# A change to a kernel

A Trainium2 kernel in raw Bass. Each change is traced through the code before it is run; then its result is given, and at the end why.

## The inputs

From the reference program:

~~~python
D_MODEL = 1024
BATCH = 1
SEQ = 256
DEPTH = 1
ATTN_HEADS = 8
ATTN_HEAD_DIM = 128
ATTN_WIDTH = ATTN_HEADS * ATTN_HEAD_DIM
MOBA_BLOCK = 256
MOBA_TOPK = 3
Q_CHUNK = 128
REL_BUCKETS = 32
REL_MAX_DIST = 128
SSM_EXPAND = 2
SSM_INNER = SSM_EXPAND * D_MODEL
SSM_HEAD_DIM = 64
SSM_HEADS = SSM_INNER // SSM_HEAD_DIM
SSM_GROUPS = 8
SSM_HEADS_PER_GROUP = SSM_HEADS // SSM_GROUPS
SSM_STATE = 128
SSM_CONV = 4
SSM_CHUNK = 256
SSM_CONV_DIM = SSM_INNER + 2 * SSM_GROUPS * SSM_STATE
FFN_HIDDEN = 2816
FFN_RES = 0.5
N_BRANCH = 2
IN_PROJ_DIM = 3 * ATTN_WIDTH + SSM_INNER + SSM_CONV_DIM + SSM_HEADS + N_BRANCH * D_MODEL
N_MOD = 9
RMS_EPS = 1e-6
kernel_name = 'hybrid_moba_ssd_macaron_block'
_drawn_inputs = setup_inputs
def setup_inputs(seed: int = 0) -> dict:
    key = jax.random.key(seed)
    ks = jax.random.split(key, 26)
    f32 = jnp.float32
    Ld = DEPTH
    nrm = lambda k, shape, s: jax.random.normal(k, shape, f32) * s
    gain = lambda k, shape: 1.0 + 0.05 * jax.random.normal(k, shape, f32)
    dt0 = jnp.exp(jax.random.uniform(ks[13], (Ld, SSM_HEADS), f32, math.log(1e-3), math.log(1e-1)))
    return {
        'x': nrm(ks[0], (BATCH, SEQ, D_MODEL), 1.0),
        'c': nrm(ks[1], (BATCH, D_MODEL), 1.0),
        'w_ada': nrm(ks[2], (Ld, D_MODEL, N_MOD * D_MODEL), 0.5 * D_MODEL ** -0.5),
        'b_ada': nrm(ks[3], (Ld, N_MOD * D_MODEL), 0.02),
        'ffn1_norm_pre': gain(ks[4], (Ld, D_MODEL)),
        'ffn1_w_in': nrm(ks[5], (Ld, D_MODEL, 2 * FFN_HIDDEN), D_MODEL ** -0.5),
        'ffn1_w_out': nrm(ks[6], (Ld, FFN_HIDDEN, D_MODEL), FFN_HIDDEN ** -0.5),
        'ffn1_norm_post': gain(ks[7], (Ld, D_MODEL)),
        'mix_norm_pre': gain(ks[8], (Ld, D_MODEL)),
        'w_in_mix': nrm(ks[9], (Ld, D_MODEL, IN_PROJ_DIM), D_MODEL ** -0.5),
        'rel_bias': nrm(ks[10], (REL_BUCKETS, ATTN_HEADS), 0.5),
        'conv_w': nrm(ks[11], (Ld, SSM_CONV, SSM_CONV_DIM), SSM_CONV ** -0.5),
        'conv_b': nrm(ks[12], (Ld, SSM_CONV_DIM), 0.01),
        'dt_bias': dt0 + jnp.log(-jnp.expm1(-dt0)),
        'a_log': jnp.log(jax.random.uniform(ks[14], (Ld, SSM_HEADS), f32, 1.0, 16.0)),
        'd_skip': gain(ks[15], (Ld, SSM_HEADS)),
        'ssm_norm_w': gain(ks[16], (Ld, SSM_INNER)),
        'proj_a': nrm(ks[17], (Ld, ATTN_WIDTH, D_MODEL), ATTN_WIDTH ** -0.5),
        'proj_b': nrm(ks[18], (Ld, SSM_INNER, D_MODEL), SSM_INNER ** -0.5),
        'w_out_mix': nrm(ks[19], (Ld, D_MODEL, D_MODEL), D_MODEL ** -0.5),
        'mix_norm_post': gain(ks[20], (Ld, D_MODEL)),
        'ffn2_norm_pre': gain(ks[21], (Ld, D_MODEL)),
        'ffn2_w_in': nrm(ks[22], (Ld, D_MODEL, 2 * FFN_HIDDEN), D_MODEL ** -0.5),
        'ffn2_w_out': nrm(ks[23], (Ld, FFN_HIDDEN, D_MODEL), FFN_HIDDEN ** -0.5),
        'ffn2_norm_post': gain(ks[24], (Ld, D_MODEL)),
    }
def setup_inputs(seed=0):
    import zlib
    import numpy as np
    out = dict(_drawn_inputs(seed))
    spreads = {}
    factors = {'ffn1_norm_pre': 5.079,
     'ffn1_norm_post': 7.493,
     'conv_b': 8.0,
     'd_skip': 8.0,
     'ssm_norm_w': 3.954,
     'mix_norm_post': 3.851,
     'ffn2_norm_pre': 5.58,
     'ffn2_norm_post': 8.0,
     'rel_bias': 3.508}
    for name, (base, spread) in spreads.items():
        noise = np.random.default_rng([zlib.crc32(name.encode()), seed]).standard_normal(out[name].shape)
        drawn = base * np.exp(spread * noise) if base else spread * noise
        out[name] = __import__('jax').numpy.asarray(drawn.astype(out[name].dtype))
    for name, factor in factors.items():
        out[name] = (out[name] * factor).astype(out[name].dtype)
    return out
~~~

## The kernel

This version passes the check below. Parts that the changes do not touch are left out, as marked.

~~~python
from contextlib import ExitStack
import numpy as np
import concourse.bass as bass
from concourse import mybir
ALU = mybir.AluOpType
ACT = mybir.ActivationFunctionType
F32 = mybir.dt.float32
F32R = mybir.dt.float32r
AX_X = mybir.AxisListType.X
P = 128
T = 256
D = 1024
KT = D // P
H = 8
HID = 2816
INNER = 2048
SH = 32
G = 8
HG = SH // G
HP = INNER // SH
TAPS = 4
# ... lines 22 to 24 left out
MODS = 9
# ... lines 26 to 29 left out
COL_C = COL_B + G * P
COL_DT = COL_C + G * P
COL_GA = COL_DT + SH
COL_GB = COL_GA + D
SH1, SC1, G1, SHM, SCM, GM, SH2, SC2, G2 = range(MODS)
PAIRS = HID // (2 * P)
# ... lines 36 to 39 left out
U_QKV = U_F1OUT + PAIRS
# ... lines 41 to 44 left out
U_GB = U_PB + 8
U_WO = U_GB + 4
U_F2IN = U_WO + 4
U_F2OUT = U_F2IN + 2 * PAIRS
UNITS = U_F2OUT + PAIRS
def build(nc, x, c, w_ada, b_ada, norms, ffn_in, ffn_out, w_in_mix, rel_bias, conv_w, conv_b,
          dt_bias, a_log, d_skip, ssm_norm_w, proj_a, proj_b, w_out_mix,
          k_ident, k_flip, k_mask, k_onehot, k_causal, bias_rows, out):
    with ExitStack() as ctx:
        def sb(name, shape, dt=F32):
            return ctx.enter_context(nc.sbuf_tensor(name, shape, dt))
        def sem(name):
            return ctx.enter_context(nc.semaphore(name))
        ps = ctx.enter_context(nc.psum_tensor("ps", [P, 8, 512], F32))
# ... lines 59 to 65 left out
        hT = sb("hT", [P, KT, T])
        work = sb("work", [P, KT, T])
        ada_ring = sb("ada_ring", [P, 2, 2048])
        ada_acc = sb("ada_acc", [P, D])
        scratch = sb("scratch", [P, 5632])
        ident = sb("ident", [P, P])
        flip = sb("flip", [P, P])
        mask = sb("mask", [P, 384])
        ones = sb("ones", [P, P])
        ones_d = sb("ones_d", [P, P])
        ones_g = sb("ones_g", [P, P])
        par1 = sb("par1", [P, P])
        par2 = sb("par2", [P, TAPS, 32])
        par3 = sb("par3", [P, 48])
        cs = sb("cs", [P, KT])
# ... lines 81 to 83 left out
        rms = sb("rms", [P, T])
        dtw = sb("dtw", [P, KT, SH])
        dtw_parts = sb("dtw_parts", [P, 2, KT, SH], F32R)
        dtw_high, dtw_low = dtw_parts[:, 0], dtw_parts[:, 1]
        dtb = sb("dtb", [P, SH])
        aexp = sb("aexp", [P, SH])
        dskip = sb("dskip", [P, INNER // P])
# ... lines 91 to 98 left out
        eps = sb("eps", [P, 1])
        rel_tab = sb("rel_tab", [BUCKETS, H])
        par = scratch[:, 4096:4480].rearrange("p (r n) -> p r n", r=3)
# ... lines 102 to 112 left out
        conv = scratch[:, 0:1024].rearrange("p (c t) -> p c t", c=4)
        ssm_z = scratch[:, 1024:1536]
        yg = scratch[:, 1536:2048].rearrange("p (c t) -> p c t", c=2)
        decay = scratch[:, 2048:3584].rearrange("p (h t) -> p h t", h=HG)
        cbm = scratch[:, 3584:3968]
# ... lines 118 to 127 stand in the diff
            sem("hankel_loaded"), sem("toep_turned"), sem("toep_ready"))
        par_turned, par_copied, cs_ready = sem("par_turned"), sem("par_copied"), sem("cs_ready")
        x_turned, x_copied = sem("x_turned"), sem("x_copied")
        ada_loaded = [sem(f"ada_loaded{i}") for i in range(4)]
        ada_used, ada_ready, ada_summed, mod_ready = (
            sem("ada_used"), sem("ada_ready"), sem("ada_summed"), sem("mod_ready"))
        ada_step = sem("ada_step")
        squared, mean_done, root_ready, rms_ready = sem("squared"), sem("mean_done"), sem("root_ready"), sem("rms_ready")
        term_ready, h_ready = sem("term_ready"), sem("h_ready")
        scaled, u_hi, u_lo = sem("scaled"), sem("u_hi"), sem("u_lo")
        silu_done, s_done, s_hi, s_lo = sem("silu_done"), sem("s_done"), sem("s_hi"), sem("s_lo")
        dtw_hi, dtw_lo, dt_done, dt_in, dt_act, dt_ready = (
            sem("dtw_hi"), sem("dtw_lo"), sem("dt_done"), sem("dt_in"), sem("dt_act"), sem("dt_ready"))
        cum_done, cum_copied, cum_turned, cum_hi, cum_lo = (
            sem("cum_done"), sem("cum_copied"), sem("cum_turned"), sem("cum_hi"), sem("cum_lo"))
        q_copied, k_copied, v_copied = sem("q_copied"), sem("k_copied"), sem("v_copied")
        scores_done, softmax_step, max_ready, exp_done, probs_ready = (
            sem("scores_done"), sem("softmax_step"), sem("max_ready"), sem("exp_done"), sem("probs_ready"))
        probs_turned, probsT_ready, v_ready, pv_done, o_hi, o_lo = (
            sem("probs_turned"), sem("probsT_ready"), sem("v_ready"), sem("pv_done"), sem("o_hi"), sem("o_lo"))
# ... lines 148 to 159 left out
        out_turned, out_copied, stored = sem("out_turned"), sem("out_copied"), sem("stored")
# ... lines 161 to 167 left out
        def _(sp):
            def load(n, parts, i=0, step=0):
                if n >= RAW:
                    sp.wait_ge(low_ready, 2 * (n - RAW) + 2 + 2 * step * i)
                for dst, src in parts:
                    sp.dma_start(dst, src).then_inc(raw_loaded[n % RAW], 16)
            def halves(n):
                return [raw[:, n % RAW, g * 1024:(g + 1) * 1024] for g in range(2)]
            def col_unit(n, w, at, i=0, step=0):
                load(n, [(dst.rearrange("p (k n) -> p k n", k=4),
                          w[512 * g:512 * g + 512, bass.ds(at, 256)].rearrange("(k p) n -> p k n", p=P))
                         for g, dst in enumerate(halves(n))], i, step)
# ... lines 180 to 198 stand in the diff
                with sp.Fori(0, (PAIRS - 2) // 3) as i:
                    for p in range(2, 5):
                        pair(p, i)
                with sp.Fori(0, PAIRS // 3) as i:
# ... lines 203 to 220 left out
            for u in range(4):
                row_unit(U_PA + u, proj_a[0], 256 * u)
            for u in range(8):
                row_unit(U_PB + u, proj_b[0], 256 * u)
            for u in range(4):
                col_unit(U_GB + u, w_in_mix[0], COL_GB + 256 * u)
# ... lines 227 to 237 stand in the diff
            pool.memset(ones[:], 1.0).then_inc(ones_set, 1)
            pool.memset(ones_d[:], 1.0 / D).then_inc(ones_set, 1)
            pool.memset(ones_g[:], HG ** -1 * HP ** -1).then_inc(ones_set, 1)
# ... lines 241 to 262 stand in the diff
                pool.dma_start(dst.rearrange("p (k n) -> p k n", k=2), ada_src(j // 4, j % 4)).then_inc(
                    ada_loaded[j % 4], 16)
            def ada_loads(first, end):
                with pool.Fori(first, end) as ch:
                    for j in range(4):
# ... lines 268 to 274 stand in the diff
            with pool.Fori(1, G) as g:
                pool.wait_ge(ssd_cum, g)
# ... lines 277 to 282 stand in the diff
                if n >= UNITS:
                    return
                act.wait_ge(raw_loaded[n % RAW], 32 * (n // RAW + 1) + 32 * (step // RAW) * i)
                for g in range(2):
                    if 2 * n + g >= GR:
                        act.wait_ge(used, split_count(n, g, i, step) - GR)
                    nc.scalar.activation(w_high[:, granule(n, g), :], raw[:, n % RAW, g * 1024:(g + 1) * 1024],
                                         ACT.Copy).then_inc(high_ready, 1)
# ... lines 291 to 298 stand in the diff
                                     ACT.Copy).then_inc(x_copied, 1)
            for b in range(4):
                act.wait_ge(x_copied, 4)
# ... lines 302 to 335 stand in the diff
                                         silu_a[:, p % 3, :].rearrange("p (k t) -> p k t", k=2),
                                         ACT.Copy).then_inc(s_hi, 1)
# ... lines 338 to 343 left out
                                             ACT.Copy).then_inc(toep_ready, 1)
                pair(1)
# ... lines 346 to 351 stand in the diff
                            split(u_out + u + 3, i, 3)
                    for u in range(PAIRS // 3 * 3, PAIRS):
                        split(u_out + u + 3)
                else:
                    with act.Fori(0, (PAIRS - 3) // 3) as i:
                        for u in range(3):
                            split(u_out + u + 3, i, 3)
                    for u in range((PAIRS - 3) // 3 * 3, PAIRS):
                        split(u_out + u + 3)
            def dt_chain():
# ... lines 362 to 364 left out
                nc.scalar.activation(dts[:, 2], dts[:, 1], ACT.Exp, scale=-1.0).then_inc(dt_act, 1)
                nc.scalar.activation(aexp[:], aexp[:], ACT.Exp).then_inc(dt_act, 1)
                act.wait_ge(dt_act, 3)
                nc.scalar.activation(dts[:, 3], dts[:, 2], ACT.Ln, bias=1.0).then_inc(dt_act, 1)
# ... lines 369 to 375 left out
            def attention(i, first):
# ... lines 377 to 382 left out
                nc.scalar.activation(qT, ps[:, 0, :].rearrange("p (h q) -> p h q", h=2), ACT.Copy,
                                     scale=float(P) ** -0.5).then_inc(q_copied, 1)
# ... lines 385 to 404 left out
            def decays(g):
                act.wait_ge(ssd_cum, g + 1)
                for j in range(HG):
                    run = ps[:, 5 + j // 2, 256 * (j % 2):256 * (j % 2) + 256]
                    nc.scalar.activation(decay[:, j, 0:256], run, ACT.Relu, scale=-1.0,
                                         bias=cum[:, 0, bass.ds(HG * g + j, 1)])
                    ins = nc.scalar.activation(decay[:, j, 256:384], run[:, 128:256], ACT.Relu, scale=-1.0,
                                               bias=cum[:, 1, bass.ds(HG * g + j, 1)])
# ... lines 413 to 415 left out
            def tap(bank, j, tile):
                nc.scalar.activation(conv[:, j, :], ps[:, bank, 256 * (j % 2):256 * (j % 2) + 256], ACT.Identity,
                                     scale=par2[:, TAPS - 1, tile], bias=par3[:, tile]).then_inc(tap_done, 1)
# ... lines 419 to 429 left out
            def ssm(g, first):
# ... lines 431 to 446 left out
                nc.scalar.activation(conv[:, 0:2, :], conv[:, 0:2, :], ACT.Silu).then_inc(conv_silu, 1)
# ... lines 448 to 452 left out
                act.wait_ge(used, 2 * n + 4 + 6 * r)
# ... lines 454 to 456 left out
                nc.scalar.activation(conv[:, 2:4, :], conv[:, 2:4, :], ACT.Silu).then_inc(conv_silu, 1)
                if not first:
                    g_sqrt(g - 1)
# ... lines 460 to 466 stand in the diff
            shift(0)
            split(1)
            split(2)
            act.wait_ge(small_loaded, 10 * 16)
            nc.scalar.activation(dtw_high, dtw[:], ACT.Copy).then_inc(dtw_hi, 1)
            act.wait_ge(bias_stored, 16)
            act.wait_ge(ada_used, 8)
            act.dma_start(hankel, bass.AP(bias_rows.tensor, 0, [[1, P], [384, H], [1, T]])).then_inc(hankel_loaded, 16)
# ... lines 475 to 485 left out
            for u in range(4):
# ... lines 487 to 492 left out
                act.wait_ge(used, 2 * (U_GA + u) + 2)
# ... lines 494 to 498 left out
            for u in range(4):
                split(U_GB + u + 3)
                act.wait_ge(used, 2 * (U_GB + u) + 2)
                if u >= 2:
                    act.wait_ge(gate_b_used, u - 1)
                nc.scalar.activation(gate_b[:, u % 2, :], ps[:, u % 2, :], ACT.Sigmoid).then_inc(gate_b_done, 1)
                act.wait_ge(mixed_b, u + 1)
                nc.scalar.activation(in_high[:, 2 * u:2 * u + 2, :], work[:, 2 * u:2 * u + 2, :],
# ... lines 507 to 519 stand in the diff
            step = [0]
            def after(ins):
                step[0] += 1
                ins.then_inc(own, 1)
                dve.wait_ge(own, step[0])
            def split(n, i=0, step=0):
                if n >= UNITS:
                    return
                for g in range(2):
                    dve.wait_ge(high_ready, split_count(n, g, i, step))
                    dve.tensor_tensor(w_low[:, granule(n, g), :], raw[:, n % RAW, g * 1024:(g + 1) * 1024],
                                      w_high[:, granule(n, g), :].bitcast(F32), ALU.subtract).then_inc(low_ready, 1)
            def ada_unit(ch, j, i=0):
# ... lines 533 to 537 left out
                src = ada_ring[:, slot, :] if slot < 2 else scratch[:, (slot - 2) * 2048:(slot - 1) * 2048]
# ... lines 539 to 554 left out
            def ada_take(ch, bank, i=0):
                dve.wait_ge(ada_summed, ch + 1 + i)
                dve.tensor_tensor(mod[:, bass.ds(ch + i, 1), :].rearrange("p a k -> p (a k)"), ps[:, bank, 0:KT],
                                  par1[:, bass.ds(KT + KT * ch + KT * i, KT)], ALU.add).then_inc(mod_ready, 1)
            def gain(m):
                return par1[:, 80 + 8 * m:88 + 8 * m]
            def make_scale_in(f):
                dve.wait_ge(mod_ready, 3 * f + 2)
                after(dve.scalar_tensor_tensor(out=scale_in[:, f, :], in0=mod[:, 3 * f + 1, :], scalar=1.0,
                                               in1=gain(2 * f), op0=ALU.add, op1=ALU.mult))
            def make_scale_out(f):
                dve.wait_ge(mod_ready, 3 * f + 3)
# ... lines 567 to 578 stand in the diff
                                             in1=u_high[:, k, :].bitcast(F32), op0=ALU.add,
                                             op1=ALU.subtract).then_inc(u_lo, 1)
                for k in range(KT):
                    dve.scalar_tensor_tensor(out=work[:, k, :], in0=hT[:, k, :], scalar=scale_in[:, f, k:k + 1],
                                             in1=rms[:], op0=ALU.mult, op1=ALU.mult).then_inc(scaled, 1)
                    if k >= 2:
# ... lines 585 to 604 stand in the diff
                    dve.tensor_tensor(silu_a[:, p % 3, :], silu_a[:, p % 3, :], ps[:, 2 * (p % 3) + 1, :],
                                      ALU.mult).then_inc(s_done, 1)
                def low(p, i=0):
                    dve.wait_ge(s_hi, PAIRS * f + p + 1 + 3 * i)
# ... lines 609 to 633 left out
                        low(p, i)
                end = PAIRS // 3 * 3 if f == 0 else (PAIRS - 3) // 3 * 3
                with dve.Fori(0, end // 3) as i:
                    for u in range(3):
                        split(u_out + u + 3, i, 3)
                for u in range(end, PAIRS):
                    split(u_out + u + 3)
            def turn_copy(i):
                dve.wait_ge(probs_turned, i + 1)
                dve.tensor_copy(v_tok, ps[:, 7, :].rearrange("p (h s d) -> p h s d", h=2, s=2)).then_inc(v_ready, 1)
# ... lines 644 to 647 left out
            def dt_chain():
                dve.wait_ge(dt_done, 1)
                dve.tensor_tensor(dts[:, 0], ps[:, 3, 0:2 * SH].rearrange("p (s h) -> p s h", s=2),
                                  dtb[:].unsqueeze(1).to_broadcast([P, 2, SH]), ALU.add).then_inc(dt_in, 1)
# ... lines 652 to 738 left out
            def ssm(g, first):
# ... lines 740 to 760 left out
                dve.tensor_tensor(cbm, ps[:, 3, 0:384], mask[:], ALU.mult).then_inc(cbm_ready, 1)
                if not first:
                    dve.wait_ge(g_lo, g)
                for q in range(2):
                    ins = dve.tensor_scalar(yg[:, q, :], conv[:, q, :], dskip[:, bass.ds(2 * g + q, 1)], None,
# ... lines 766 to 790 stand in the diff
            ada_take(GM, 0)
# ... lines 792 to 798 stand in the diff
                attention(i, False)
# ... lines 800 to 813 left out
            for b in range(4):
                dve.wait_ge(used, 2 * U_PB)
# ... lines 816 to 832 left out
            for u in range(4):
# ... lines 834 to 838 left out
                dve.tensor_tensor(work[:, 2 * u:2 * u + 2, :], work[:, 2 * u:2 * u + 2, :],
                                  gate_b[:, u % 2, :].rearrange("p (k t) -> p k t", k=2),
                                  ALU.add).then_inc(mixed_b, 1)
# ... lines 842 to 845 left out
            ada_take(G2, 1)
# ... lines 847 to 875 stand in the diff
                        at = slice(P * m, P * m + P)
                        ins = three(ps[:, bank + m // 2, T * (m % 2):T * (m % 2) + T],
                                    w_high[:, granule(n, g), at], w_low[:, granule(n, g), at],
# ... lines 879 to 891 stand in the diff
                    ins = pe.matmul(ps[:, bank, k:k + 1], ada_acc[:, P * k:P * k + P], ones[:, 0:1],
                                    start=True, stop=True)
                ins.then_inc(ada_summed, 1)
            def ffn(f, u_in, u_out):
# ... lines 896 to 907 stand in the diff
                    pe.wait_ge(mod_ready, SC1 + 1)
                    pe.wait_ge(par_copied, 3)
                    pe.wait_ge(bias_copied, 1)
                    for b in range(4):
                        ins = pe.matmul(ps[:, 4 + b, :], flip[:], hankel[:, 2 * b:2 * b + 2, :], start=True, stop=True)
# ... lines 913 to 921 left out
                pe.wait_ge(s_done, PAIRS * f + PAIRS - 2)
                if f == 0:
                    pe.wait_ge(mod_ready, GM)
                out_unit(0)
# ... lines 926 to 934 stand in the diff
                pe.wait_ge(k_copied, i + 1)
# ... lines 936 to 950 left out
            def values(i):
                pe.wait_ge(probsT_ready, i + 1)
                pe.wait_ge(v_ready, i + 1)
                for h in range(2):
                    pe.matmul(ps[:, 7, T * h + P:T * h + T], v_tok[:, h, 1, :], probsT[:, h, 256:384],
                              start=True, stop=False, skip_group_check=True)
                    ins = pe.matmul(ps[:, 7, T * h:T * h + T], v_tok[:, h, 0, :], probsT[:, h, 0:256],
                                    start=False, stop=True, skip_group_check=True)
                ins.then_inc(pv_done, 1)
            def attention(i, first):
# ... lines 961 to 967 stand in the diff
                        for k in range(KT):
                            at = slice(s * P, s * P + P)
                            dst = ps[:, 3, SH * s:SH * s + SH]
                            pe.matmul(dst, u_high[:, k, at], dtw_high[:, k, :], start=(k == 0), stop=False,
                                      skip_group_check=True)
                            pe.matmul(dst, u_high[:, k, at], dtw_low[:, k, :], start=False, stop=False,
                                      skip_group_check=True)
                            ins = pe.matmul(dst, u_low[:, k, at], dtw_high[:, k, :], start=False, stop=(k == KT - 1),
                                            skip_group_check=True)
# ... lines 977 to 982 left out
                if first:
# ... lines 984 to 986 left out
                    pe.matmul(ps[:, 3, 3 * SH:4 * SH], ones[:], da[:, 0, :], start=True, stop=False,
                              skip_group_check=True)
                    pe.matmul(ps[:, 3, 3 * SH:4 * SH], mask[:, 0:P], da[:, 1, :], start=False, stop=True,
                              skip_group_check=True).then_inc(cum_done, 1)
# ... lines 991 to 1003 left out
            def stage_in(g):
# ... lines 1005 to 1013 left out
                for j in range(HG):
                    dst = ps[:, 5 + j // 2, T * (j % 2):T * (j % 2) + T]
# ... lines 1016 to 1018 left out
            def stage_y(g):
                pe.wait_ge(w_ready, g + 1)
                pe.wait_ge(xdt_ready, g + 1)
                for j in range(HG):
                    half, at = 64 * (j % 2), T * (j // 2)
# ... lines 1024 to 1034 left out
            def ssm(g, first):
# ... lines 1036 to 1057 left out
                else:
                    pe.wait_ge(g_rms, g)
                    pe.wait_ge(xdt_ready, g)
                    pe.wait_ge(seg_done, g)
# ... lines 1062 to 1069 stand in the diff
                for s in range(2):
                    at = T * (k % 2) + P * s
                    ins = pe.transpose(ps[:, k // 2, at:at + P], x_tok[:, s, k * P:k * P + P], ident[:])
# ... lines 1073 to 1093 stand in the diff
            ssm(0, True)
            with pe.Fori(1, G) as g:
# ... lines 1096 to 1125 left out
            for u in range(4):
                if u == 0:
                    pe.wait_ge(mod_ready, SC2 + 1)
                if u >= 2:
                    pe.wait_ge(gate_b_done, u - 1)
                col_unit(U_GB + u, u % 2)
# ... lines 1132 to 1154 stand in the diff
def constants():
    m = np.arange(384)
    rel = (T - 1) - m
# ... lines 1158 to 1188 left out
~~~

## The check

Each version is built for the chip and then run in the instruction-level simulator with its race detector on. The run must end, and the outputs must be finite and agree with the reference within bounds. A version can fail by a data race, a semaphore race, a deadlock, NaN or inf, wrong values, a read of memory that it has not written, or a refusal by the build. The simulator fills memory that was never written with NaN and refuses most reads of bytes that still belong to an earlier tile.

## Change 1, to the kernel above

~~~diff
--- before.py
+++ after.py
@@ -118,10 +118,12 @@
         xdt = scratch[:, 4096:4608].rearrange("p (s h d) -> p s h d", s=2, h=HG)
         gsq = scratch[:, 4608:5120].rearrange("p (c t) -> p c t", c=2)
         rms_g = scratch[:, 5120:5376]
+        out_tok = scratch[:, 0:2048].rearrange("p (b s d) -> p b s d", b=4, s=2)
         gate_b = scratch[:, 0:1024].rearrange("p (r n) -> p r n", r=2)
         raw_loaded = [sem(f"raw_loaded{i}") for i in range(RAW)]
         high_ready, low_ready, used = sem("high_ready"), sem("low_ready"), sem("used")
         const_loaded, par_loaded, x_loaded = sem("const_loaded"), sem("par_loaded"), sem("x_loaded")
+        c_loaded, c_turned, part_done = sem("c_loaded"), sem("c_turned"), sem("part_done")
         small_loaded, ones_set = sem("small_loaded"), sem("ones_set")
         onehot_loaded, bias_made, bias_copied, bias_stored, hankel_loaded, toep_turned, toep_ready = (
             sem("onehot_loaded"), sem("bias_made"), sem("bias_copied"), sem("bias_stored"),
@@ -180,19 +182,35 @@
             def row_unit(n, w, at, i=0, step=0):
                 load(n, [(dst, w[bass.ds(at + P * g, P), :]) for g, dst in enumerate(halves(n))], i, step)
             with nc.allow_non_contiguous_dma(reason="small"):
-                sp.dma_start(par[0:8, 0, :], c.rearrange("a (r n) -> (a r) n", n=P)).then_inc(par_loaded, 16)
+                sp.dma_start(ident[:], k_ident).then_inc(const_loaded, 16)
+                sp.dma_start(par[0:8, 0, :], c.rearrange("a (r n) -> (a r) n", n=P)).then_inc(c_loaded, 16)
+                sp.dma_start(work[:].rearrange("p k t -> p (k t)").rearrange("p (s d) -> p s d", s=2),
+                             x[0].rearrange("(s p) d -> p s d", p=P)).then_inc(x_loaded, 16)
                 sp.dma_start(par[8:80, 0, :], b_ada.rearrange("a (r n) -> (a r) n", n=P)).then_inc(par_loaded, 16)
                 for m, g in enumerate(norms):
                     sp.dma_start(par[80 + 8 * m:88 + 8 * m, 0, :],
                                  g.rearrange("a (r n) -> (a r) n", n=P)).then_inc(par_loaded, 16)
-                sp.dma_start(ident[:], k_ident).then_inc(const_loaded, 16)
-                sp.dma_start(work[:].rearrange("p k t -> p (k t)").rearrange("p (s d) -> p s d", s=2),
-                             x[0].rearrange("(s p) d -> p s d", p=P)).then_inc(x_loaded, 16)
-            sp.wait_ge(ada_loaded[3], 16)
+            sp.wait_ge(ada_loaded[0], 32)
+            def small_loads():
+                with nc.allow_non_contiguous_dma(reason="small"):
+                    for dst, src in (
+                            (par[:, 1, :], conv_w[0].rearrange("t (r n) -> (t r) n", n=P)),
+                            (par[0:32, 2, :], conv_b.rearrange("a (r n) -> (a r) n", n=P)),
+                            (par[32:48, 2, :], ssm_norm_w.rearrange("a (r n) -> (a r) n", n=P)),
+                            (flip[:], k_flip),
+                            (mask[:], k_mask),
+                            (dtw[:], w_in_mix[0][:, COL_DT:COL_DT + SH].rearrange("(k p) n -> p k n", p=P)),
+                            (dtb[:], dt_bias.partition_broadcast(P)),
+                            (aexp[:], a_log.partition_broadcast(P)),
+                            (dskip[0:HP, :], d_skip[0].rearrange("(r s) -> s r", s=2)[0:1, :].partition_broadcast(HP)),
+                            (dskip[HP:P, :], d_skip[0].rearrange("(r s) -> s r", s=2)[1:2, :].partition_broadcast(HP))):
+                        sp.dma_start(dst, src).then_inc(small_loaded, 16)
             def ffn(f, u_in, u_out):
                 w_in, w_out = ffn_in[f], ffn_out[f]
                 def pair(p, i=0):
                     col_unit(u_in + 2 * p, w_in, 256 * p + 768 * i, i, 6)
+                    if f == 0 and p == 0:
+                        small_loads()
                     col_unit(u_in + 2 * p + 1, w_in, HID + 256 * p + 768 * i, i, 6)
                 pair(0)
                 pair(1)
@@ -227,11 +245,11 @@
             for u in range(4):
                 row_unit(U_WO + u, w_out_mix[0], 256 * u)
             ffn(1, U_F2IN, U_F2OUT)
-            for s in range(2):
-                sp.wait_ge(out_copied, 2 * s + 2)
-                sp.dma_start(out[0, s * P:(s + 1) * P, :],
-                             work[:].rearrange("p k t -> p (k t)")[:, s * D:(s + 1) * D]).then_inc(stored, 16)
-            sp.wait_ge(stored, 32)
+            for b in range(4):
+                sp.wait_ge(out_copied, b + 1)
+                sp.dma_start(out[0, :, 256 * b:256 * b + 256].rearrange("(s p) d -> p s d", p=P),
+                             out_tok[:, b]).then_inc(stored, 16)
+            sp.wait_ge(stored, 4 * 16)
         @block.gpsimd
         def _(pool):
             pool.memset(eps[:], EPS).then_inc(ones_set, 1)
@@ -241,22 +259,6 @@
             def ada_src(chunk, k2):
                 return w_ada[0][k2 * 256:(k2 + 1) * 256, bass.ds(chunk * D, D)].rearrange("(k p) n -> p k n", p=P)
             for j in range(8):
-                if j == 4:
-                    with nc.allow_non_contiguous_dma(reason="small"):
-                        pool.dma_start(par[:, 1, :], conv_w[0].rearrange("t (r n) -> (t r) n", n=P)).then_inc(small_loaded, 16)
-                        pool.dma_start(par[0:32, 2, :], conv_b.rearrange("a (r n) -> (a r) n", n=P)).then_inc(small_loaded, 16)
-                        pool.dma_start(par[32:48, 2, :],
-                                       ssm_norm_w.rearrange("a (r n) -> (a r) n", n=P)).then_inc(small_loaded, 16)
-                        pool.dma_start(flip[:], k_flip).then_inc(small_loaded, 16)
-                        pool.dma_start(mask[:], k_mask).then_inc(small_loaded, 16)
-                        pool.dma_start(dtw[:], w_in_mix[0][:, COL_DT:COL_DT + SH].rearrange("(k p) n -> p k n", p=P)
-                                       ).then_inc(small_loaded, 16)
-                        pool.dma_start(dtb[:], dt_bias.partition_broadcast(P)).then_inc(small_loaded, 16)
-                        pool.dma_start(aexp[:], a_log.partition_broadcast(P)).then_inc(small_loaded, 16)
-                        for half in range(2):
-                            pool.dma_start(dskip[half * 64:half * 64 + 64, :],
-                                           d_skip[0].rearrange("(r s) -> s r", s=2)[half:half + 1, :].partition_broadcast(64)
-                                           ).then_inc(small_loaded, 16)
                 if j >= 4:
                     pool.wait_ge(ada_used, j - 3)
                 dst = ada_ring[:, j % 4, :] if j % 4 < 2 else scratch[:, (j % 4 - 2) * 2048:(j % 4 - 1) * 2048]
@@ -268,7 +270,13 @@
                         pool.wait_ge(ada_used, 4 * ch + j - 1)
                         pool.dma_start(ada_ring[:, j % 2, :].rearrange("p (k n) -> p k n", k=2),
                                        ada_src(ch, j)).then_inc(ada_loaded[j % 2], 16)
+            def add_part(f):
+                for b in range(4):
+                    pool.wait_ge(term_ready, KT * f + 2 * b + 2)
+                    pool.tensor_tensor(hT[:, 2 * b:2 * b + 2, :], hT[:, 2 * b:2 * b + 2, :],
+                                       work[:, 2 * b:2 * b + 2, :], ALU.add).then_inc(h_ready, 1)
             ada_loads(G1, SH2)
+            add_part(0)
             pool.wait_ge(const_loaded, 16)
             pool.wait_ge(dt_done, 1)
             pool.tensor_copy(sel, ident[0:SH, 0:HG].unsqueeze(2).to_broadcast([SH, HG, P])).then_inc(sel_ready, 1)
@@ -277,6 +285,8 @@
                 pool.tensor_copy(sel, ident[0:SH, bass.ds(HG * g, HG)].unsqueeze(2).to_broadcast([SH, HG, P])
                                  ).then_inc(sel_ready, 1)
             ada_loads(SH2, MODS)
+            add_part(1)
+            add_part(2)
         @block.scalar
         def _(act):
             def split(n, i=0, step=0):
@@ -291,8 +301,8 @@
             act.dma_start(rel_tab[:], rel_bias).then_inc(onehot_loaded, 16)
             act.dma_start(onehot, k_onehot).then_inc(onehot_loaded, 16)
             act.dma_start(causal, k_causal).then_inc(onehot_loaded, 16)
-            act.wait_ge(par_copied, 1)
-            nc.scalar.activation(cs[:], par1[:, 0:KT], ACT.Silu).then_inc(cs_ready, 1)
+            act.wait_ge(c_turned, 1)
+            nc.scalar.activation(cs[:], ps[:, 4, 0:KT], ACT.Silu).then_inc(cs_ready, 1)
             for b in range(4):
                 act.wait_ge(x_turned, b + 1)
                 nc.scalar.activation(hT[:, 2 * b:2 * b + 2, :], ps[:, b, :].rearrange("p (k t) -> p k t", k=2),
@@ -302,34 +312,43 @@
                 act.wait_ge(x_turned, 4)
                 nc.scalar.activation(work[:, 2 * b:2 * b + 2, :], hT[:, 2 * b:2 * b + 2, :],
                                      ACT.Square).then_inc(squared, 1)
-            def root(m, bank):
+            def exp_table():
+                nc.scalar.preload_act_table_set("natural_log_exp_and_others")
+            def inverse_root(m, bank):
                 act.wait_ge(mean_done, m + 1)
-                nc.scalar.activation(rms[:], ps[:, bank, 0:T], ACT.Sqrt, bias=eps[:]).then_inc(root_ready, 1)
+                nc.scalar.activation(rms[:], ps[:, bank, 0:T], ACT.Ln, bias=eps[:]).then_inc(root_ready, 1)
+                act.wait_ge(root_ready, m + 1)
+                nc.scalar.activation(rms[:], rms[:], ACT.Exp, scale=-0.5).then_inc(rms_ready, 1)
             def shift(f):
                 for k in range(KT):
                     act.wait_ge(scaled, KT * f + k + 1)
                     nc.scalar.activation(u_high[:, k, :], work[:, k, :], ACT.Identity,
                                          bias=mod[:, 3 * f, k:k + 1]).then_inc(u_hi, 1)
             def after_part(f, bank, last=False):
-                act.wait_ge(used, 2 * (U_QKV, U_F2IN, UNITS)[f])
                 for b in range(4):
+                    if b < 3:
+                        act.wait_ge(part_done, 3 * f + b + 1)
+                    else:
+                        act.wait_ge(used, 2 * (U_QKV, U_F2IN, UNITS)[f])
                     nc.scalar.activation(work[:, 2 * b:2 * b + 2, :],
                                          ps[:, bank + b, :].rearrange("p (k t) -> p k t", k=2),
                                          ACT.Square).then_inc(squared, 1)
-                root(2 * f + 1, 0)
+                inverse_root(2 * f + 1, 0)
                 if last:
                     return
                 for b in range(4):
                     act.wait_ge(h_ready, 4 * f + b + 1)
                     nc.scalar.activation(work[:, 2 * b:2 * b + 2, :], hT[:, 2 * b:2 * b + 2, :],
                                          ACT.Square).then_inc(squared, 1)
-                root(2 * f + 2, 1)
+                inverse_root(2 * f + 2, 1)
             def ffn(f, u_in, u_out):
                 def pair(p, i=0):
                     n = u_in + 2 * p
                     split(n + 3, i, 6)
                     split(n + 4, i, 6)
                     act.wait_ge(used, 2 * n + 4 + 12 * i)
+                    if f == 0 and p == 0:
+                        act.wait_ge(par_turned, 3)
                     nc.scalar.activation(silu_a[:, p % 3, :], ps[:, 2 * (p % 3), :], ACT.Silu).then_inc(silu_done, 1)
                     act.wait_ge(s_done, PAIRS * f + p + 1 + 3 * i)
                     nc.scalar.activation(in_high[:, bass.ds(2 * p + 6 * i, 2), :],
@@ -346,6 +365,7 @@
                 with act.Fori(0, (PAIRS - 2) // 3) as i:
                     for p in range(2, 5):
                         pair(p, i)
+                exp_table()
                 if f == 0:
                     with act.Fori(0, PAIRS // 3) as i:
                         for u in range(3):
@@ -460,7 +480,8 @@
                     g_split(g - 1)
                 split(n + 5, r, 3)
                 act.wait_ge(used, 2 * n + 6 + 6 * r)
-            root(0, 6)
+            exp_table()
+            inverse_root(0, 6)
             act.wait_ge(bias_copied, 1)
             act.dma_start(bias_rows, causal).then_inc(bias_stored, 16)
             split(0)
@@ -507,13 +528,14 @@
                                      ACT.Copy).then_inc(m_hi, 1)
             for n in range(U_WO, U_F2IN):
                 split(n + 3)
+            exp_table()
             after_part(1, 2)
             shift(2)
             ffn(1, U_F2IN, U_F2OUT)
             after_part(2, 4, last=True)
             for b in range(4):
                 act.wait_ge(out_turned, b + 1)
-                nc.scalar.activation(work[:].rearrange("p k t -> p (k t)")[:, b * 512:(b + 1) * 512], ps[:, b, :],
+                nc.scalar.activation(out_tok[:, b], ps[:, b, :].rearrange("p (s d) -> p s d", s=2),
                                      ACT.Copy).then_inc(out_copied, 1)
         @block.vector
         def _(dve):
@@ -567,12 +589,8 @@
                 after(dve.scalar_tensor_tensor(out=scale_out[:, f, :], in0=mod[:, 3 * f + 2, :],
                                                scalar=1.0 if f == 1 else 0.5, in1=gain(2 * f + 1),
                                                op0=ALU.mult, op1=ALU.mult))
-            def make_rms(m):
-                dve.wait_ge(root_ready, m + 1)
-                dve.reciprocal(rms[:], rms[:]).then_inc(rms_ready, 1)
-                dve.wait_ge(rms_ready, m + 1)
             def in_norm(f):
-                make_rms(2 * f)
+                dve.wait_ge(rms_ready, 2 * f + 1)
                 def low(k):
                     dve.wait_ge(u_hi, KT * f + k + 1)
                     dve.scalar_tensor_tensor(out=u_low[:, k, :], in0=work[:, k, :], scalar=mod[:, 3 * f, k:k + 1],
@@ -585,20 +603,13 @@
                         low(k - 2)
                 low(KT - 2)
                 low(KT - 1)
-            def after_part(f, bank):
-                make_rms(2 * f + 1)
-                def add(b):
-                    dve.wait_ge(term_ready, KT * f + 2 * b + 2)
-                    dve.tensor_tensor(hT[:, 2 * b:2 * b + 2, :], hT[:, 2 * b:2 * b + 2, :],
-                                      work[:, 2 * b:2 * b + 2, :], ALU.add).then_inc(h_ready, 1)
+            def scale_part(f, bank):
+                dve.wait_ge(rms_ready, 2 * f + 2)
                 for k in range(KT):
                     dve.scalar_tensor_tensor(out=work[:, k, :],
                                              in0=ps[:, bank + k // 2, T * (k % 2):T * (k % 2) + T],
                                              scalar=scale_out[:, f, k:k + 1], in1=rms[:], op0=ALU.mult,
                                              op1=ALU.mult).then_inc(term_ready, 1)
-                    if k % 2 == 0 and k >= 2:
-                        add(k // 2 - 1)
-                add(3)
             def ffn(f, u_in, u_out):
                 def gate(p, i=0):
                     dve.wait_ge(silu_done, PAIRS * f + p + 1 + 3 * i)
@@ -766,25 +777,27 @@
                                             ALU.mult)
                 ins.then_inc(skip_ready, 1)
                 dve.wait_ge(skip_ready, g + 1)
-            dve.wait_ge(par_turned, 1)
-            dve.tensor_copy(par1[:], ps[:, 4, 0:P]).then_inc(par_copied, 1)
             dve.wait_ge(cs_ready, 1)
             for j in range(4):
                 ada_unit(SH1, j)
-            ada_take(SH1, 7)
+            dve.wait_ge(par_turned, 1)
+            dve.tensor_copy(par1[:], ps[:, 4, 0:P]).then_inc(par_copied, 1)
             dve.wait_ge(bias_made, 1)
             dve.tensor_tensor(causal, causal, ps[0:H, 5, 0:384], ALU.add).then_inc(bias_copied, 1)
+            dve.wait_ge(par_copied, 1)
+            ada_take(SH1, 7)
             for j in range(4):
+                if j == 3:
+                    split(0)
                 ada_unit(SC1, j)
             ada_take(SC1, 7)
             make_scale_in(0)
-            split(0)
             in_norm(0)
             split(1)
-            split(2)
             dve.wait_ge(par_turned, 3)
             dve.tensor_copy(par2[:].rearrange("p t r -> p (t r)"), ps[:, 4, P:2 * P]).then_inc(par_copied, 1)
             dve.tensor_copy(par3[:], ps[:, 4, 2 * P:2 * P + 48]).then_inc(par_copied, 1)
+            split(2)
             dve.wait_ge(dtw_hi, 1)
             dve.tensor_tensor(dtw_low, dtw[:], dtw_high.bitcast(F32), ALU.subtract).then_inc(dtw_lo, 1)
             ffn(0, U_F1IN, U_F1OUT)
@@ -792,7 +805,7 @@
             make_scale_out(0)
             make_scale_in(1)
             make_scale_out(1)
-            after_part(0, 4)
+            scale_part(0, 4)
             in_norm(1)
             attention(0, True)
             with dve.Fori(1, H // 2) as i:
@@ -847,29 +860,31 @@
             make_scale_out(2)
             for n in range(U_WO, U_F2IN):
                 split(n + 3)
-            after_part(1, 2)
+            scale_part(1, 2)
             in_norm(2)
             ffn(1, U_F2IN, U_F2OUT)
-            after_part(2, 4)
+            scale_part(2, 4)
         @block.tensor
         def _(pe):
             def three(out, k_high, k_low, x_high, x_low, start, stop):
                 pe.matmul(out, k_high, x_high, start=start, stop=False, skip_group_check=True)
                 pe.matmul(out, k_high, x_low, start=False, stop=False, skip_group_check=True)
                 return pe.matmul(out, k_low, x_high, start=False, stop=stop, skip_group_check=True)
-            def col_unit(n, bank, i=0, step=0):
+            def col_unit(n, bank, i=0, step=0, fresh=None):
                 for g in range(2):
                     pe.wait_ge(low_ready, split_count(n, g, i, step))
                     wh = w_high[:, granule(n, g), :].rearrange("p (k n) -> p k n", k=4)
                     wl = w_low[:, granule(n, g), :].rearrange("p (k n) -> p k n", k=4)
                     for k in range(4):
+                        kt = 4 * g + k
+                        if fresh is not None:
+                            pe.wait_ge(u_lo, fresh + kt + 1)
                         for c2 in range(2):
-                            kt = 4 * g + k
                             ins = three(ps[:, bank, T * c2:T * c2 + T], wh[:, k, P * c2:P * c2 + P],
                                         wl[:, k, P * c2:P * c2 + P], u_high[:, kt, :], u_low[:, kt, :],
                                         kt == 0 and c2 == 0, kt == KT - 1)
                     ins.then_inc(used, 1)
-            def row_unit(n, bank, kt, first, last, i=0, step=0):
+            def row_unit(n, bank, kt, first, last, i=0, step=0, norm=None):
                 for g in range(2):
                     pe.wait_ge(low_ready, split_count(n, g, i, step))
                     for m in range(8):
@@ -879,13 +894,21 @@
                                     in_high[:, bass.ds(kt + g, 1), :].rearrange("p a t -> p (a t)"),
                                     in_low[:, bass.ds(kt + g, 1), :].rearrange("p a t -> p (a t)"),
                                     first and g == 0 and m % 2 == 0, last and g == 1)
+                        if norm is not None and g == 1 and m in (1, 3, 5):
+                            ins.then_inc(part_done, 1)
+                        if norm is not None and g == 1 and m in (3, 5):
+                            mean_part(2 * norm + 1, 0, m // 2 - 1)
                     ins.then_inc(used, 1)
-            def mean(m, bank):
-                for k in range(KT):
-                    if k % 2 == 0:
-                        pe.wait_ge(squared, 4 * m + k // 2 + 1)
-                    ins = pe.matmul(ps[:, bank, 0:T], ones_d[:], work[:, k, :], start=(k == 0), stop=(k == KT - 1))
-                ins.then_inc(mean_done, 1)
+            def mean_part(m, bank, b):
+                pe.wait_ge(squared, 4 * m + b + 1)
+                for k in (2 * b, 2 * b + 1):
+                    ins = pe.matmul(ps[:, bank, 0:T], ones_d[:], work[:, k, :], start=(k == 0), stop=(k == KT - 1),
+                                    skip_group_check=True)
+                if b == 3:
+                    ins.then_inc(mean_done, 1)
+            def mean(m, bank, first=0):
+                for b in range(first, 4):
+                    mean_part(m, bank, b)
             def ada_sum(ch, bank, i=0):
                 pe.wait_ge(ada_ready, ch + 1 + i)
                 for k in range(KT):
@@ -896,12 +919,16 @@
                 def pair(p, i=0):
                     if p >= 2:
                         pe.wait_ge(s_done, PAIRS * f + p - 1 + 3 * i)
-                    col_unit(u_in + 2 * p, 2 * (p % 3), i, 6)
+                    col_unit(u_in + 2 * p, 2 * (p % 3), i, 6, KT * (0, 2)[f] if p == 0 else None)
+                    if f == 0 and p == 0:
+                        pe.wait_ge(small_loaded, 10 * 16)
+                        pe.transpose(ps[:, 4, P:2 * P], par[:, 1, :], ident[:]).then_inc(par_turned, 1)
+                        pe.transpose(ps[:, 4, 2 * P:2 * P + 48], par[0:48, 2, :], ident[0:48, 0:48]).then_inc(par_turned, 1)
                     col_unit(u_in + 2 * p + 1, 2 * (p % 3) + 1, i, 6)
                 def out_unit(u, i=0):
                     pe.wait_ge(s_lo, PAIRS * f + u + 1 + 3 * i)
-                    row_unit(u_out + u, 4, 2 * u + 6 * i, u == 0, u == PAIRS - 1, i, 3)
-                pe.wait_ge(u_lo, KT * (0, 2)[f] + KT)
+                    row_unit(u_out + u, 4, 2 * u + 6 * i, u == 0, u == PAIRS - 1, i, 3,
+                             norm=(0, 2)[f] if u == PAIRS - 1 else None)
                 pair(0)
                 if f == 0:
                     pe.wait_ge(hankel_loaded, 16)
@@ -926,9 +953,13 @@
                 if f == 0:
                     pe.wait_ge(s_done, PAIRS - 1)
                     ada_sum(GM, 0)
+                else:
+                    pe.wait_ge(s_done, 2 * PAIRS)
                 with pe.Fori(0, (PAIRS - 2) // 3) as i:
                     for u in range(1, 4):
                         out_unit(u, i)
+                if f == 0:
+                    pe.wait_ge(mod_ready, GM + 1)
                 out_unit(PAIRS - 1)
             def scores(i):
                 pe.wait_ge(q_copied, i + 1)
@@ -961,7 +992,7 @@
                 n, r = U_QKV, (0 if first else i)
                 if not first:
                     pe.wait_ge(q_copied, i)
-                col_unit(n, 0, r, 3)
+                col_unit(n, 0, r, 3, KT if first else None)
                 if first:
                     pe.wait_ge(dtw_lo, 1)
                     for s in range(2):
@@ -1062,8 +1093,8 @@
                     pe.wait_ge(y_skip, g)
                 stage_in(g)
             pe.wait_ge(const_loaded, 16)
-            pe.wait_ge(par_loaded, 8 * 16)
-            pe.transpose(ps[:, 4, 0:P], par[:, 0, :], ident[:]).then_inc(par_turned, 1)
+            pe.wait_ge(c_loaded, 16)
+            pe.transpose(ps[:, 4, 0:KT], par[0:KT, 0, :], ident[0:KT, 0:KT]).then_inc(c_turned, 1)
             pe.wait_ge(x_loaded, 16)
             x_tok = work[:].rearrange("p k t -> p (k t)").rearrange("p (s d) -> p s d", s=2)
             for k in range(KT):
@@ -1073,21 +1104,18 @@
                 if k % 2 == 1:
                     ins.then_inc(x_turned, 1)
             pe.wait_ge(ones_set, 4)
-            mean(0, 6)
             pe.wait_ge(onehot_loaded, 3 * 16)
             pe.matmul(ps[0:H, 5, 0:384], rel_tab[:], onehot, start=True, stop=True).then_inc(bias_made, 1)
+            pe.wait_ge(par_loaded, 7 * 16)
+            pe.wait_ge(cs_ready, 1)
+            pe.transpose(ps[:, 4, 0:P], par[:, 0, :], ident[:]).then_inc(par_turned, 1)
+            mean(0, 6)
             ada_sum(SH1, 7)
-            pe.wait_ge(small_loaded, 10 * 16)
-            pe.wait_ge(par_copied, 1)
-            pe.transpose(ps[:, 4, P:2 * P], par[:, 1, :], ident[:]).then_inc(par_turned, 1)
-            pe.transpose(ps[:, 4, 2 * P:2 * P + 48], par[0:48, 2, :], ident[0:48, 0:48]).then_inc(par_turned, 1)
             pe.wait_ge(mod_ready, 1)
             ada_sum(SC1, 7)
             ffn(0, U_F1IN, U_F1OUT)
-            pe.wait_ge(mod_ready, GM + 1)
-            mean(1, 0)
+            mean(1, 0, 2)
             mean(2, 1)
-            pe.wait_ge(u_lo, 2 * KT)
             attention(0, True)
             with pe.Fori(1, H // 2) as i:
                 attention(i, False)
@@ -1132,23 +1160,23 @@
             pe.wait_ge(gate_b_used, 2)
             for u in range(4):
                 pe.wait_ge(m_lo, u + 1)
-                row_unit(U_WO + u, 2, 2 * u, u == 0, u == 3)
+                row_unit(U_WO + u, 2, 2 * u, u == 0, u == 3, norm=1 if u == 3 else None)
                 if u == 0:
                     pe.wait_ge(gate_b_done, 4)
                     ada_sum(G2, 1)
-            mean(3, 0)
+            mean(3, 0, 2)
             pe.wait_ge(mod_ready, MODS)
             mean(4, 1)
             ffn(1, U_F2IN, U_F2OUT)
-            mean(5, 0)
+            mean(5, 0, 2)
             pe.wait_ge(rms_ready, 6)
-            for s in range(2):
-                for b in range(2):
-                    for k in range(4):
-                        kt = 4 * b + k
-                        pe.wait_ge(h_ready, 8 + kt // 2 + 1)
-                        ins = pe.transpose(ps[:, 2 * s + b, P * k:P * k + P], hT[:, kt, s * P:s * P + P], ident[:])
-                    ins.then_inc(out_turned, 1)
+            for b in range(4):
+                pe.wait_ge(h_ready, 8 + b + 1)
+                for k in range(2):
+                    for s in range(2):
+                        ins = pe.transpose(ps[:, b, T * s + P * k:T * s + P * k + P],
+                                           hT[:, 2 * b + k, s * P:s * P + P], ident[:])
+                ins.then_inc(out_turned, 1)
 _INS = ['x', 'c', 'w_ada', 'b_ada', 'ffn1_norm_pre', 'ffn1_w_in', 'ffn1_w_out', 'ffn1_norm_post', 'mix_norm_pre',
         'w_in_mix', 'rel_bias', 'conv_w', 'conv_b', 'dt_bias', 'a_log', 'd_skip', 'ssm_norm_w', 'proj_a', 'proj_b',
         'w_out_mix', 'mix_norm_post', 'ffn2_norm_pre', 'ffn2_w_in', 'ffn2_w_out', 'ffn2_norm_post']
~~~

### Trace

1. Hunks in order.
 - Names: `out_tok` = scratch[0:2048]; semaphores `c_loaded`, `c_turned`, `part_done`.
 - SP: ident first, `c` on `c_loaded`, then x, b_ada and norms on `par_loaded`. The wait becomes `ada_loaded[0] >= 32`. `small_loads()` moves from the Pool queue to SP, inside pair 0 of ffn 0. The store runs in four blocks from `out_tok`.
 - Pool: small loads removed; `add_part(f)` takes the residual adds.
 - Act: `cs` from PSUM bank 4; Ln/Exp replaces Sqrt plus reciprocal; `after_part` waits on `part_done`; table preloads; `out_copied` writes `out_tok`.
 - DVE: `make_rms` and the adds go; par1 copy moves after four ada units; splits move.
 - PE: `fresh`, `norm`, `mean_part`, moved transposes, reordered epilogue.

2. Par load counts. `par_loaded` receives b_ada plus one per norm. The old total was c + b_ada + norms = 8, so there are 6 norms; the new total is 7, matching `par_loaded, 7 * 16`. `c_loaded` gets 16 and PE waits for 16. The ten small loads (conv_w, conv_b, ssm_norm_w, flip, mask, dtw, dtb, aexp, two dskip) give 160; the waits ask for 160. HP = 64, so the dskip halves are unchanged.

3. Does a small load overwrite a live buffer? `par` is scratch[4096:4480], three rows of 128. Small loads write rows 1 and 2; row 0 is read by the PE transpose. The bytes are disjoint. The ada ring slots 2 and 3 are scratch[0:4096], also disjoint.

4. Who reads flip and mask? PE reads `flip[:]` after pair 0, in the f == 0 branch, and pair 0 now holds `pe.wait_ge(small_loaded, 160)`. Act waits `small_loaded` 160 before `dtw_high`. DVE's `dtw[:]` read follows `dtw_hi`, set by Act after that wait. The readers are covered.

5. Can `small_loads()` deadlock? It sits after col_unit 0's load, in SP's program order. SP's wait before it is `ada_loaded[0] >= 32`: slot 0 receives j = 0 and then j = 4, and j = 4 waits `ada_used >= 1`. That needs DVE's first SH1 unit, which needs `cs_ready`, `c_turned`, `c_loaded` and ident, all issued before the wait. Units 0 to RAW-1 load without waiting. RAW is in an unseen line; the split distance of 3 and `raw_loaded` use suggest it exceeds zero, so unit 0 does not wait. Act splits 0,1,2 and waits `small_loaded` after split(2). Units 1 and 2 come behind the small loads, none needing consumption. PE waits `small_loaded` in pair 0 after col_unit 0. No cycle there.

6. `ada_loaded[0] >= 32` on SP: two DMAs share it, but j = 4 is issued only after `ada_used` 1, which follows the first one's full landing. Later increments: Pool's further loads to slot 0 need `ada_used` progress, so the wait value may already be exceeded, which is harmless unless the detector wants ordering; the passing `ada_loaded[3]` wait has the same shape with monotone counts.

7. c path. PE transposes par[0:8] to ps bank 4 columns 0:8, increments `c_turned`; Act Silu reads bank 4. PE later writes ps[:,4,0:P] after `cs_ready >= 1`, so the read is finished. Between them PE writes banks 0–3 (x) and 5. DVE copies par1 after `par_turned` 1. PE's conv write of bank 4 now occurs after col_unit 0. Does it wait for DVE's par1 copy? `pe.wait_ge(par_copied, 1)` was removed. PE passes `pe.wait_ge(mod_ready, 1)`; that increment comes from `ada_take(SH1, 7)`, which DVE issues after `dve.wait_ge(par_copied, 1)`. So it is ordered transitively.

8. Par1's ordering on DVE: `ada_take` reads par1 after `wait_ge(par_copied, 1)`; `make_scale_in` follows. Act's old `par_copied` wait went with `cs`. Act's remaining reads of par1 are not visible; `mod` is read after `scaled`.

9. Bank 4 again: Act's f == 0, p == 0 wait `par_turned, 3` before silu_a write. silu_a's location is unseen, plausibly over `par`; the wait protects rows 1 and 2. DVE's split(2) moves after par2/par3 copies that wait `par_turned` 3. PE reaches those transposes after col_unit 0, which needs `low_ready` for unit 0 (split(0), moved before the last SC1 ada unit), and `u_lo` 1..8 from in_norm(0). Then `small_loaded`. split(1) and (2) are not needed by then. DVE waits, PE proceeds: no cycle. Act: split(0) is before shift? The printed Act order is `inverse_root(0,6)`, dma after `bias_copied`, split(0), shift(0). DVE's split(0) waits `high_ready`, Act split(0) waits `bias_stored`? No, that wait follows split(2). split(0) needs `bias_copied`, which DVE issues earlier. `inverse_root(0,6)` needs `mean_done` 1.

10. Is `mean(0, 6)` reachable? PE now waits `par_loaded` and `cs_ready`, then the transpose, then mean. `squared` comes from Act after x copies; Act's cs precedes. Fine. Pair 1 split order on Act: shift(0) waits `scaled` k, DVE's in_norm waits `rms_ready` 1, and make_scale_in needs SC1's ada_sum after mod_ready. PE reaches it. Fine.
 Act's dtw_high waits small_loaded, then `bias_stored`, `ada_used 8` and hankel into a region overlapping scratch; hankel is needed by PE only after pair 0.

11. SP and hankel versus Act: PE's pair 0 second unit needs split(1), done before on both engines. Closed by program order.

12. Now `rms`. Act writes Ln into rms, waits `root_ready`, then Exp in place. Who still reads rms then? m = 1: DVE's in_norm(0) reads finished long before (`scaled`, `u_lo`). m = 2: Act's inverse_root(2) writes rms after `h_ready` 1..4. h_ready b comes from Pool after `term_ready` 2b+2; h_ready 4 needs all eight DVE reads of rms done. Closed by `act.wait_ge(h_ready, 4 * f + b + 1)`.
 exp(-0.5 ln(v+eps)) equals the inverse root; both functions are in `natural_log_exp_and_others`.

13. `work` in after_part: Act writes squares in blocks b. PE's mean_part reads work; DVE scale_part writes work after `rms_ready`, hence after `mean_done`. Pool reads work and writes hT; Act then squares hT into work after h_ready b, so Pool's read of block b is done. in_norm(1) writes work after `rms_ready` 3, which follows mean 2.
 At the start of after_part(0), work's earlier readers, among them in_norm's u_low and Act's shift(0), are covered by ffn progress.

14. `part_done`: for norm, m in 1,3,5 of the last unit, g == 1: banks 4,5,6 complete. Three per norm, values 3f+1..3f+3. Act reads bank 4 while PE writes banks 5–7; b = 3 waits `used`. Is `used` still correct? It is incremented on `ins` after m = 7. Yes, the mean_part result is not assigned to ins.
 mean_part at m = 3 gives index 0, at m = 5 index 1; `mean(…, first=2)` does 2 and 3. Start at k == 0, stop at 7. Bank 0 accumulates across other banks' matmuls without interference.

15. Bank 0 freedom while mean_part writes it. f = 0: `ada_sum(GM, 0)` writes bank 0 and DVE reads it; `pe.wait_ge(mod_ready, GM + 1)` now precedes out_unit(PAIRS-1). Could that deadlock? DVE's `ada_take(GM, 0)` is issued after `ffn(0)`, which ends with splits of units up to u_out+PAIRS+2, i.e. three units past the last output. Those splits wait `high_ready` from Act. For f = 0, Act's splits end in the same range, but each waits `used` (`split_count(n,g) - GR`). 
 The values: PAIRS = 2816 // 256 = 11. DVE's `end` is 9, then u = 9 and 10 split units U_F1OUT+12 and U_F1OUT+13, all inside `ffn(0, ...)`, before `ada_take(GM, 0)`.

16. How large is GR? Inside the Fori bodies `granule(n, g)` takes no `i`, while the output loop steps 3 units, that is 6 granules, per trip. The same slot must recur each trip, so GR divides 6. Splits 0 to 2 run ahead and fill six granules, so GR = 6 at most. `split_count(n, g, i, step)` is used as the 1-based granule number: `used` gains two per unit, and waits such as `used, 2 * (U_GB + u) + 2` confirm the scale.

17. Running the end of ffn 0. PE finishes output units 0..9, so `used` = 2·U_F1OUT + 20. It then stops at `pe.wait_ge(mod_ready, GM + 1)`, value 6. The sixth `mod_ready` increment is on `ada_take(GM, 0)`.
 Act reaches u = 10: split(U_F1OUT+13). Granule g = 0 has count 2·U_F1OUT + 27 and waits `used >= 2·U_F1OUT + 21`; g = 1 waits 22. Only output unit 10 raises `used` past 20. Act stops.
 DVE at the same split waits `high_ready` for that granule, which Act has not written. DVE stops before `ada_take(GM, 0)`.
 So PE waits for DVE, DVE for Act, and Act for PE. Before the change the GM wait stood after `ffn(0, ...)`, past unit 10, so the ring was open. A smaller GR only tightens it.

18. Could an earlier `mod_ready` source supply 6? `mod_ready` rises once per chunk in `ada_take`; `out_unit(0)` needs 5 (`GM`), and the sixth is GM's own take. No other visible increment exists.

19. Remaining places, briefly. `else: pe.wait_ge(s_done, 2 * PAIRS)` frees bank 0 for ffn 1. Pool's `add_part` touches hT and work, both SBUF, legal for GpSimd. `out_tok` [P,4,2,256] matches a 512-column bank, and the epilogue transposes follow `rms_ready` 6. No earlier failure appears there.

20. Weighing: the ring in step 17 has no schedule-dependent part; every edge is a program-order or semaphore wait, and it is met during ffn 0, before any output. The forecast is a deadlock at the last unit of the first FFN's output projection.

Verdict before the run: it deadlocks (chance of passing: 4 in 100).

### Result

The version deadlocked.

~~~text
DeadlockException: Deadlock detected!
simulate(): machine quiescent with 25 timeline(s) still parked — deadlock:
  core 0 I-2148: parked on SemWait { wait: SyncWait { sync_type: semaphore, id: 103, ant_name: Some("high_ready"), wait_mode: sem_ge_imm, wait_value: Some(71), wait_reg: None }, receive_overhead_ns: 7 }
  core 0 I-4006: parked on SemWait { wait: SyncWait { sync_type: semaphore, id: 133, ant_name: Some("mod_ready"), wait_mode: sem_ge_imm, wait_value: Some(6), wait_reg: None }, receive_overhead_ns: 12 }
[cut]
~~~

## Trying a fix

Step 17's ring: `high_ready` 71 is DVE's split(U_F1OUT+13), `mod_ready` 6 PE's wait; Act's line is cut. DVE must take GM before that split. Same slip: `mean_part` in the last unit awaits squares behind Act's split needing that unit's `used`, in ffn 0 and U_WO; those splits must follow the squares.

~~~diff
--- before.py
+++ after.py
@@ -334,4 +334,6 @@
                                          ps[:, bank + b, :].rearrange("p (k t) -> p k t", k=2),
                                          ACT.Square).then_inc(squared, 1)
+                if not last:
+                    split((U_QKV, U_F2IN)[f] + 2)
                 inverse_root(2 * f + 1, 0)
                 if last:
@@ -371,5 +373,5 @@
                         for u in range(3):
                             split(u_out + u + 3, i, 3)
-                    for u in range(PAIRS // 3 * 3, PAIRS):
+                    for u in range(PAIRS // 3 * 3, PAIRS - 1):
                         split(u_out + u + 3)
                 else:
@@ -527,5 +529,5 @@
                 nc.scalar.activation(in_high[:, 2 * u:2 * u + 2, :], work[:, 2 * u:2 * u + 2, :],
                                      ACT.Copy).then_inc(m_hi, 1)
-            for n in range(U_WO, U_F2IN):
+            for n in range(U_WO, U_F2IN - 1):
                 split(n + 3)
             exp_table()
@@ -648,4 +650,6 @@
                     for u in range(3):
                         split(u_out + u + 3, i, 3)
+                if f == 0:
+                    ada_take(GM, 0)
                 for u in range(end, PAIRS):
                     split(u_out + u + 3)
@@ -802,5 +806,4 @@
             dve.tensor_tensor(dtw_low, dtw[:], dtw_high.bitcast(F32), ALU.subtract).then_inc(dtw_lo, 1)
             ffn(0, U_F1IN, U_F1OUT)
-            ada_take(GM, 0)
             make_scale_out(0)
             make_scale_in(1)
~~~

After DVE's output Fori, PE has passed `ada_sum(GM, 0)`, so the take frees bank 0 without waiting on unit 10. Act then squares on `part_done`, PE finishes, and Act's deferred split (U_QKV+2, U_F2IN+2) keeps the granule order and counts. FFN 1 has no split left at its end. Left-out Act lines likely call `after_part(0, 4)` right after ffn 0. The remaining risk is a race hidden behind the deadlock in the many moved waits. Chance of passing: 80 in 100.

The patched version passed the check.

The run confirms that the patched version ends, free of races and with values in bounds; it was not run on a chip. The patch cures both rings. `part_done`, `mean_part` in the last units and the early GM wait stay. It moves Act's splits of units U_QKV + 2 and U_F2IN + 2 behind the squares; the second granule of each could not be split before the last unit ended in any case. No run tested the deferred splits alone. The call order around `after_part(0, 4)` was a guess at left-out lines.

## Why change 1 failed

The rule, from the code: an engine may not wait for work that itself waits, through other engines, for something later in that engine's own program. Before the change PE waited for the GM chunk only after `ffn(0, ...)`, and for the squares of `after_part` only after the FFN or the U_WO loop that they follow, so the last unit's `used` had already released the prefetch splits. The same rule decides the second ring, which the unpatched version never reached: a partial reduction inside a unit may not need squares that Act computes after a split waiting for that unit's end. A chip would hang too; the Trainium skill's page on debugging hangs lists unsatisfiable semaphore waits as a cause.

The trace in hindsight. Step 17 decided it, with step 15's order and step 18's count; all three hold.

Step 14 is incomplete: it checks the counts of `part_done` and `used` but does not trace `mean_part`'s `squared` wait, so it misses the second ring.

Step 16 rests on the left-out `granule` and GR. Its "at most" follows from GR dividing 6; six granules filled ahead, the other reason given, would show at least 6. The result settles GR = 6: DVE passed `high_ready` 70 and stalled at 71 with `used` at 64. Step 9's placing of silu_a and step 5's RAW are guesses on left-out lines; the result leaves silu_a's place open.

To carry over. When a wait, or a partial reduction that contains one, is moved earlier in an engine's program, follow each engine that must satisfy it through its remaining program order, prefetch splits included, and compare the thresholds of its waits, here those on `used`, with the counts reached at the moved wait.
